# A change to a kernel

A Trainium2 kernel in Tile. Each change is traced through the code before it is run; then its result is given, and at the end why.

## The inputs

From the reference program:

~~~python
D_MODEL = 2048
BATCH = 1
SEQ = 256
DEPTH = 1
GRID_W = 64
CTX_LEN = 256
GLA_HEADS = 8
GLA_DK = 64
GLA_DV = 128
GLA_RANK = 16
GLA_TAU = 16.0
GLA_CHUNK = 64
DIFF_HEADS = 8
DIFF_DQK = 64
DIFF_DV = 128
D_FF = 5632
CONV_W = 3
Q_BLOCK = 128
ROPE_THETA = 10000.0
EPS = 1e-6
GLA_QK = GLA_HEADS * GLA_DK
GLA_V = GLA_HEADS * GLA_DV
DIFF_QK = DIFF_HEADS * 2 * DIFF_DQK
DIFF_V = DIFF_HEADS * DIFF_DV
IN_SIZES = [GLA_QK, GLA_QK, GLA_V, GLA_V, GLA_RANK, GLA_RANK, DIFF_QK, DIFF_QK, DIFF_V]
D_IN = sum(IN_SIZES)
IN_OFFSETS = [int(v) for v in np.cumsum(IN_SIZES)[:-1]]
kernel_name = "hybrid_gla_diffattn_convffn_dit_block"
~~~

The reference program's inputs, by name, type and shape:

~~~text
x: float32 [1, 256, 2048]
c: float32 [1, 2048]
ctx: float32 [1, 256, 2048]
c_ctx: float32 [2048]
w_ada: float32 [1, 2048, 12288]
b_ada: float32 [1, 12288]
norm1_w: float32 [1, 2048]
w_in: float32 [1, 2048, 6176]
w_a_up_f: float32 [1, 16, 512]
b_a_f: float32 [1, 512]
w_a_up_b: float32 [1, 16, 512]
b_a_b: float32 [1, 512]
gla_onorm_w: float32 [1, 128]
diff_qnorm_w: float32 [1, 64]
diff_knorm_w: float32 [1, 64]
lambda_q1: float32 [1, 64]
lambda_k1: float32 [1, 64]
lambda_q2: float32 [1, 64]
lambda_k2: float32 [1, 64]
diff_onorm_w: float32 [1, 128]
w_proj_gla: float32 [1, 1024, 2048]
w_proj_diff: float32 [1, 1024, 2048]
w_gate: float32 [1, 2048, 4096]
b_gate: float32 [1, 4096]
w_out: float32 [1, 2048, 2048]
norm2_w: float32 [1, 2048]
w_up: float32 [1, 2048, 11264]
conv_w: float32 [1, 3, 11264]
conv_b: float32 [1, 11264]
w_down: float32 [1, 5632, 2048]
~~~

## The kernel

This version passes the check below. Parts that the changes do not touch are left out, as marked.

~~~python
import math
from contextlib import ExitStack
import numpy as np
import concourse.bass as bass
import concourse.tile as tile
from concourse import mybir
F32 = mybir.dt.float32
F32R = mybir.dt.float32r
BF16 = mybir.dt.bfloat16
U8 = mybir.dt.uint8
AF = mybir.ActivationFunctionType
ALU = mybir.AluOpType
AX = mybir.AxisListType
PSUM = bass.MemoryType.PSUM
P = 128
D = 2048
T = 256
KT = D // P
HEADS = 8
DK = 64
DV = 128
RANK = 16
NPAIR = HEADS // 2
FF = 5632
FT = FF // P
GRID_W = 64
EPS = 1e-6
LAM_INIT = 0.8 - 0.6 * math.exp(-0.3 * 0)
GQ, GK, GV, GR, GA, DQ, DKO, DVO = 0, 512, 1024, 2048, 3072, 3104, 4128, 5152
LEVELS = [64, 32, 16, 8, 4, 2, 1]
C0 = 480
CR = (HEADS * DV - C0) // 2
NGK = 2
PSH = 4
PSH2 = 4
SCP = (0,1,3,6)
SWW = 32 + C0 + (NGK + 1) * P
UPS = 6
NRM = [(0, 0)] * 2 + [(j, j + 1) for j in range(12)] + [(12, 14), (14, 16)]
_VEC = {}
_o = 0
for _n, _w in [("b_ada", 96), ("norm1", 16), ("norm2", 16), ("ba", 8), ("gonorm", 1), ("qnorm", 1),
               ("knorm", 1), ("donorm", 1), ("b_gate", 32), ("lam", 256), ("conv_w", 3 * 2 * FT),
               ("conv_b", 2 * FT)]:
    _VEC[_n] = (_o, _w)
    _o += _w
NVEC = _o
NV1 = _VEC["lam"][0]
def _cols(w, cols):
    k = w.shape[0]
    return np.ascontiguousarray(w[:, cols].reshape(k // P, P, -1).transpose(1, 0, 2))
def _tiles(w, starts):
    k = w.shape[0]
    return np.ascontiguousarray(
        np.stack([w[:, s:s + P].reshape(k // P, P, P).transpose(1, 0, 2) for s in starts]))
def _vec_tiles(v):
    return v.reshape(-1, P).T
def _lay_out(i):
    a = {}
    x, ctx = np.asarray(i["x"])[0], np.asarray(i["ctx"])[0]
    w_ada = np.asarray(i["w_ada"])[0]
    w_in = np.asarray(i["w_in"])[0]
    both = np.concatenate([x.T, ctx.T], axis=1)
    a["xt"] = np.ascontiguousarray(both.reshape(KT, P, 2 * T).transpose(1, 0, 2))
    c2 = np.stack([np.asarray(i["c"])[0], np.asarray(i["c_ctx"])])
    a["crow"] = c2.reshape(1, 2 * D)
    a["ccol"] = np.ascontiguousarray(c2.reshape(2, KT, P).transpose(2, 1, 0))
    g1 = np.empty((2, KT // 2, P, 2 * D), w_ada.dtype)
    for q, g in np.ndindex(2, KT // 2):
        w = w_ada[:, q * D + 2 * g * P:q * D + 2 * (g + 1) * P]
        if q == 0 or g in SCP:
            g1[q, g] = w.reshape(KT, P, 2 * P).transpose(1, 0, 2).reshape(P, 2 * D)
        else:
            g1[q, g] = w.T.reshape(2, P, D).transpose(1, 0, 2).reshape(P, 2 * D)
    a["w_sh1"], a["w_sc1"] = g1
    a["w_ada"] = np.ascontiguousarray(w_ada[:, 2 * D:].T.reshape(64, P, D))
    sweep = list(range(GA, GA + 32)) + list(range(GV, GV + C0)) + list(range(GK, GK + NGK * P)) + list(range(DKO, DKO + P))
    a["w_sw"] = np.ascontiguousarray(w_in[:, sweep].reshape(KT, P, SWW))
    v1 = [w_in[:, GV + C0 + CR * j:GV + C0 + CR * (j + 1)] for j in range(2)]
    a["w_gv"] = np.ascontiguousarray(np.stack([w.reshape(8, 2, P, CR).transpose(0, 2, 1, 3) for w in v1]))
    v2 = [w_in[:, DVO + 512 * j:DVO + 512 * (j + 1)] for j in range(2)]
    a["w_dv"] = np.ascontiguousarray(np.stack([w.reshape(8, 2, P, 512).transpose(0, 2, 1, 3) for w in v2]))
    starts = ([GK + P * j for j in range(NGK, 4)] + [GQ + P * j for j in range(4)] + [DKO + P * j for j in range(1, 8)]
              + [DQ + P * j for j in range(8)] + [GR + P * j for j in range(8)])
    a["w_in"] = _tiles(w_in, starts)
    a["w_gate"] = _tiles(np.asarray(i["w_gate"])[0], range(0, 2 * D, P))
    pg, pd = np.asarray(i["w_proj_gla"])[0], np.asarray(i["w_proj_diff"])[0]
    a["w_proj"] = _tiles(np.concatenate([pg, pd], axis=0), range(0, D, P))
    a["w_out"] = _tiles(np.asarray(i["w_out"])[0], range(0, D, P))
    w_up = np.asarray(i["w_up"])[0]
    order = [s for j in range(FT) for s in (j * P, FF + j * P)]
    first = np.concatenate([w_up[:, s:s + P] for s in order[:UPS]], axis=1)
    a["w_up0"] = np.ascontiguousarray(first.reshape(KT, P, UPS * P))
    a["w_up"] = _tiles(w_up, order[UPS:])
    a["w_down"] = _tiles(np.asarray(i["w_down"])[0], range(0, D, P))
    wf, wb = np.asarray(i["w_a_up_f"])[0], np.asarray(i["w_a_up_b"])[0]
    wa = np.zeros((32, NPAIR, 2, P), wf.dtype)
    wa[:RANK, :, 0] = wf.reshape(RANK, NPAIR, P)
    wa[RANK:, :, 1] = wb.reshape(RANK, NPAIR, P)
    a["w_a"] = np.tile(wa, (3, 1, 1, 1))
    vec = {
        "b_ada": _vec_tiles(np.asarray(i["b_ada"])[0]),
        "norm1": _vec_tiles(np.asarray(i["norm1_w"])[0]),
# ... lines 104 to 106 left out
        "qnorm": np.tile(np.asarray(i["diff_qnorm_w"])[0], 2)[:, None],
        "knorm": np.tile(np.asarray(i["diff_knorm_w"])[0], 2)[:, None],
# ... lines 109 to 112 left out
        "lam": np.tile(np.concatenate([np.asarray(i[n])[0] for n in
# ... lines 114 to 122 left out
    sign = np.tile(np.repeat([-1.0, 1.0], 16), 2)[:, None]
    cos, sin = np.cos(ang), np.sin(ang) * sign
    rope = np.stack([np.tile(cos, (2, 1)), np.tile(sin, (2, 1))], axis=1)
# ... lines 126 to 133 left out
def layer_kernel(tc, I, out):
    nc = tc.nc
    V, S, G, PE = nc.vector, nc.scalar, nc.gpsimd, nc.tensor
    es = ExitStack()
    with es:
        cp = es.enter_context(tc.tile_pool(name="const", bufs=1))
        st = es.enter_context(tc.tile_pool(name="stream", bufs=1))
        hp = es.enter_context(tc.tile_pool(name="acts", bufs=1))
        ps = es.enter_context(tc.tile_pool(name="psum", bufs=1, space=PSUM))
        def acc_bank(name):
            return ps.tile([P, 512], F32, tag="acc", bufs=4, name=name)
        def aux_bank(name, j=0):
            return ps.tile([P, 512], F32, tag=f"aux{j}", bufs=2, name=name)
        ccol = cp.tile([P, KT, 2], F32, name="ccol")
        ident = cp.tile([P, P], F32, name="ident")
        bones = cp.tile([P, P], F32R, name="bones")
        ones = cp.tile([P, P], F32R, name="ones")
        vec = cp.tile([P, NVEC], F32, name="vec")
        rope = cp.tile([P, 2, T], F32, name="rope")
        masks = cp.tile([P, len(LEVELS), P], U8, name="masks")
        V.memset(ones.bitcast(F32), 1.0)
        epsb = cp.tile([P, 1], F32, name="epsb")
        V.memset(epsb, EPS)
        def vcol(name, j=0, n=1):
            o = _VEC[name][0] + j
            return vec[:, o:o + n]
        def after(later, earlier):
            tc.add_manual_dep(later.ins, earlier.ins.name,
                              mybir.DependencyInfo(mybir.DependencyClass.NoSync, mybir.DependencyReason.DATA),
                              reason="activation table order")
        def act_table(name, earlier):
            t = S.preload_act_table_set(name)
            for e in earlier:
                after(t, e)
            return t
# ... lines 169 to 171 left out
        def flush():
            while later:
                later.pop(0)()
        def split(raw, n):
            hi = st.tile([P, 512], F32R, tag="hi", bufs=4, name="whi")
            lo = st.tile([P, 512], F32R, tag="lo", bufs=4, name="wlo")
            copied[0] = S.copy(hi[:, :n], raw)
            splits[0] += 1
            e = G if splits[1] and splits[0] % splits[1] == 0 else V
            i = e.tensor_tensor(lo[:, :n], raw, hi[:, :n].bitcast(F32), op=ALU.subtract)
            if e is V:
                copied[1] = i
            return hi, lo
        def fetch(src, n):
            raw = st.tile([P, 1024], F32, tag="raw", bufs=4, name="wraw")
            nc.sync.dma_start(raw[:, :n], src)
            return raw
        def split_act(hi, lo, x):
            S.copy(hi, x)
            V.tensor_tensor(lo, x, hi.bitcast(F32), op=ALU.subtract)
        def col_tile(src, acts, b):
            nk = src.shape[1]
            for k0 in range(0, nk, 8):
# ... lines 195 to 198 left out
                for kk in range(kn):
# ... lines 200 to 203 left out
                    sl = slice(kk % 4 * P, (kk % 4 + 1) * P)
                    parts = [(b.rearrange("p (a b) -> p a b", a=2), whi, acts[k]), (b[:, T:], wlo, acts[k][:, 1, :])]
                    last = k == nk - 1
                    for o, w, act in parts[::-1] if last else parts:
                        PE.matmul(o, w[:, sl], act, start=k == 0 and w is whi, stop=last and w is whi)
        def added(dst, b):
            S.copy(dst, b[:, :T])
            V.tensor_tensor(dst, b[:, T:], dst, op=ALU.add)
        def row_tile(o, k, whi, wlo, sl, hi, lo, ts, first, last):
            PE.matmul(o, hi[k][:, ts], whi[:, sl], start=first, stop=False)
            PE.matmul(o, lo[k][:, ts], whi[:, sl], start=False, stop=False)
            PE.matmul(o, hi[k][:, ts], wlo[:, sl], start=False, stop=last)
        def newton_in(v, y, t, table=None):
            i = S.activation(y, v, AF.Ln)
            if table is not None:
                after(i, table)
            exps.append(S.activation(y, y, AF.Exp, scale=-0.5))
            V.tensor_tensor(t, v, y, op=ALU.mult)
            V.tensor_tensor(t, t, y, op=ALU.mult)
            V.scalar_tensor_tensor(y, t, -3.0, y, op0=ALU.add, op1=ALU.mult)
        def newton(pool, v, n, tag, table=None):
            y = pool.tile([P, n], F32, tag=tag + "y", name=tag + "y")
            t = pool.tile([P, n], F32, tag=tag + "t", name=tag + "t")
            newton_in(v[:, :n], y, t, table)
            return y
        exps = []
        A = [hp.tile([P, 2, T], F32R, name=f"A{k}") for k in range(KT)]
        B = [hp.tile([P, 2, T], F32R, tag=f"c{k}", name=f"B{k}") for k in range(KT)]
        C = []
        hl, hc = [([x[:, 1, :] for x in X], [x[:, 0, :] for x in X]) for X in (A, B)]
        def both_tile(b, k, whi, wlo, sl, first, last):
            for j, (hi, lo) in enumerate((hl, hc)):
                o = b[:, j * T:(j + 1) * T]
                PE.matmul(o, whi[:, sl], hi[k], start=first and j == 0, stop=False)
                PE.matmul(o, whi[:, sl], lo[k], start=False, stop=False)
                PE.matmul(o, wlo[:, sl], hi[k], start=False, stop=last and j == 1)
        cb = cp.tile([P, D], F32, name="cb")
        sweep = [acc_bank(f"sweep{j}") for j in range(4)] + [aux_bank(f"sweep{j}", 1 - j // 6) for j in range(4, 7)]
        with tc.tile_pool(name="first", bufs=1) as p1:
            def ada_slot():
                return p1.tile([P, 1024], F32, tag="ada", bufs=17, name="ada")
            rows = [st.tile([P, 1024], F32, tag="raw", bufs=4, name="row")[0:1, :] for _ in range(4)]
            nc.sync.dma_start(ccol, I["ccol"])
            cbc = p1.tile([P, D], F32, name="cbc")
            ccol_s = p1.tile([P, KT, 32], F32, name="ccol_s")
            sel = p1.tile([P, 2], F32, name="sel")
            ada = {}
            def load_ada(g):
                ada[g] = [ada_slot() for _ in range(8)]
                for q in range(8):
                    nc.sync.dma_start(ada[g][q], I["w_sh1" if q < 4 else "w_sc1"][g, :, q % 4 * 1024:(q % 4 + 1) * 1024])
            xt = [ada_slot().rearrange("p (a b) -> p a b", a=2) for _ in range(8)]
            for j in range(8):
                nc.sync.dma_start(xt[j], I["xt"][:, 2 * j:2 * j + 2, :])
            for q in range(4):
                nc.sync.dma_start(rows[q], I["crow"][:, q * 1024:(q + 1) * 1024])
            nc.sync.dma_start(ident, I["ident"])
            nc.sync.dma_start(vec[:, :NV1], I["vec"][:, :NV1])
            load_ada(0)
            for q in range(4):
                G.partition_broadcast((cb if q < 2 else cbc)[:, q % 2 * 1024:(q % 2 + 1) * 1024], rows[q])
            V.memset(ccol_s, 0.0)
            V.tensor_reduce(sel, ident.rearrange("p (a b) -> p b a", a=4)[:, :2, :], axis=AX.X, op=ALU.add)
            silus = [S.activation(ccol_s[:, :, :2], ccol, AF.Silu)]
            silus += [S.activation(t, t, AF.Silu) for t in (cb, cbc)]
            junk = p1.tile([P, 512], BF16, name="junk")
            sc_raw = p1.tile([P, KT, 2, 4], F32, name="sc_raw")
            b1 = p1.tile([P, KT], F32, name="b1")
            nw1 = p1.tile([P, KT], F32, name="nw1")
            quarters = [slice(q * 512, (q + 1) * 512) for q in range(4)]
            def ada_rows(w):
                ab = aux_bank("ab")
                for kk in range(KT):
                    j = 32 * (kk % 4)
                    PE.matmul(ab[j:j + 32, :T], ccol_s[:, kk, :], w[kk // 4][:, kk % 4 * T:(kk % 4 + 1) * T],
                              start=kk < 4, stop=kk >= KT - 4, tile_position=(0, j))
                row = p1.tile([P, T], F32, tag="row", bufs=1, name="row")
                S.copy(row, ab[:, :T])
                ab = aux_bank("abT")
                for u in range(2):
                    PE.matmul(ab[:, 2 * u:2 * u + 2], row[:, u * P:(u + 1) * P], sel, start=True, stop=True)
                return ab
            def shift(g):
                sh = p1.tile([P, 2, 2], F32, tag="sh", bufs=2, name="sh")
                ab = ada_rows(ada[g][:4])
                for u in range(2):
                    S.activation(sh[:, u], ab[:, 2 * u:2 * u + 2], AF.Identity, bias=vcol("b_ada", 2 * g + u))
                return sh
            def scale(g):
                sc = p1.tile([P, 2, 2], F32, tag="sc", bufs=2, name="sc")
                ab = ada_rows(ada[g][4:]) if g in SCP else None
                for u in range(2):
                    k = 2 * g + u
                    if g in SCP:
                        raw = ab[:, 2 * u:2 * u + 2]
                    else:
                        raw = sc[:, u]
                        for q in range(4):
                            w = ada[g][4 + 2 * u + q // 2][:, quarters[q % 2]]
                            V.tensor_tensor_reduce(junk, w, cb[:, quarters[q]], 1.0, 0.0, op0=ALU.mult,
                                                   op1=ALU.add, accum_out=sc_raw[:, k, 0, q:q + 1])
                            prod = p1.tile([P, 512], F32, tag="sq", bufs=3, name="prod")
                            G.tensor_tensor(prod, w, cbc[:, quarters[q]], op=ALU.mult)
                            S.activation(prod, prod, AF.Copy, accum_out=sc_raw[:, k, 1, q:q + 1])
                        V.tensor_reduce(raw, sc_raw[:, k], axis=AX.X, op=ALU.add)
                    V.tensor_scalar(sc[:, u], raw, b1[:, k:k + 1], nw1[:, k:k + 1], op0=ALU.add, op1=ALU.mult)
                return sc
            V.tensor_scalar(b1, vcol("b_ada", 16, 16), 1.0, None, op0=ALU.add)
            V.tensor_scalar(nw1, vcol("norm1", 0, 16), -0.5, None, op0=ALU.mult)
            ss = aux_bank("ss")
            sa = [p1.tile([P, 2 * T], F32, tag=t, name=f"sa_{t}") for t in ("n1y", "n1t")]
            for k in range(KT):
                xk = xt[k // 2][:, k % 2, :]
                if k < 2:
                    S.activation(sa[k], xk, AF.Square)
                    continue
                sq = p1.tile([P, 2 * T], F32, tag="sq", bufs=3, name="sq")
                if k % 4 == 3:
                    G.tensor_tensor(sq, xk, xk, op=ALU.mult)
                else:
                    S.activation(sq, xk, AF.Square)
                V.tensor_tensor(sa[k % 2], sa[k % 2], sq, op=ALU.add)
            V.tensor_tensor(sa[0], sa[0], sa[1], op=ALU.add)
            PE.matmul(ss, ones.bitcast(F32), sa[0], start=True, stop=True)
            v1 = p1.tile([P, 512], F32, tag="sq", bufs=3, name="v1")
            V.tensor_scalar(v1, ss, 1.0 / D, EPS, op0=ALU.mult, op1=ALU.add)
            z1 = newton(p1, v1, 512, "n1", act_table("natural_log_exp_and_others", silus))
            sh0, sc0 = shift(0), scale(0)
            def stage(g, sh, sc):
                for u in range(2):
                    k = 2 * g + u
                    xk = xt[g][:, u, :]
                    (V if k == 0 else G).tensor_tensor(xk, xk, z1, op=ALU.mult)
                    for j, (hi, lo) in enumerate((hl, hc)):
                        xj = xk[:, j * T:(j + 1) * T]
                        S.activation(xj, xj, AF.Identity, bias=sh[:, u, j:j + 1], scale=sc[:, u, j:j + 1])
                        split_act(hi[k], lo[k], xj)
            load_ada(1)
            stage(0, sh0, sc0)
            for k in range(KT):
                if k % 2 == 0 and k // 2 + 1 < KT // 2:
                    if k // 2 + 2 < KT // 2:
                        load_ada(k // 2 + 2)
                    stage(k // 2 + 1, shift(k // 2 + 1), scale(k // 2 + 1))
                raw = fetch(I["w_sw"][k], SWW)
                whi, wlo = split(raw[:, :32 + C0], 32 + C0)
                last = k == KT - 1
                for t in range(4):
                    hi, lo = (hl, hc)[t // 2]
                    row_tile(sweep[t][:, :32 + C0], k, whi, wlo, slice(0, 32 + C0), hi, lo,
                             slice((t % 2) * P, (t % 2 + 1) * P), k == 0, last)
                whi, wlo = split(raw[:, 32 + C0:SWW], SWW - 32 - C0)
                for g in range(3):
                    both_tile(sweep[4 + g], k, whi, wlo, slice(g * P, (g + 1) * P), k == 0, last)
        mraw = st.tile([P, 1024], F32, tag="raw", bufs=4, name="mraw")
        tc.keep_in_program_order(nc.sync.dma_start(mraw, I["masks"].rearrange("p a b -> p (a b)")))
        G.tensor_copy(masks.rearrange("p a b -> p (a b)"), mraw[:, :len(LEVELS) * P])
        G.tensor_copy(bones, mraw[:, len(LEVELS) * P:])
        tc.keep_in_program_order(nc.sync.dma_start(rope, I["rope"]))
        tc.keep_in_program_order(nc.sync.dma_start(vec[:, NV1:], I["vec"][:, NV1:]))
        r2 = es.enter_context(ExitStack())
        p2 = r2.enter_context(tc.tile_pool(name="mix", bufs=1))
        oy = [p2.tile([P, 2 * T + 4], F32, tag=f"oy{p}", name=f"oy{p}")[:, :2 * T] for p in range(NPAIR)]
        gr = [p2.tile([P, 2 * T + 4], F32, tag=f"gr{p}", name=f"gr{p}")[:, :2 * T] for p in range(NPAIR)]
        dk = [p2.tile([P, 2 * T + 4], F32, tag=f"dk{h}", name=f"dk{h}")[:, :2 * T] for h in range(HEADS)]
        def norm_tiles():
            return [tp.tile([P, 512], F32, tag=t, name=t) for t in ("nraw", "nsq", "hny", "hnt")]
        def sums(o, m, sq, halves=None):
            n = sq.shape[1]
            hi, lo = halves or split(sq, n)
            PE.matmul(o, m, hi[:, :n], start=True, stop=False)
            PE.matmul(o, m, lo[:, :n], start=False, stop=True)
        def heads_norm(b, wname, done, o, sq, y, t):
            n = o.shape[1]
            if n == T:
                added(o, b)
                S.activation(sq, o, AF.Square)
            else:
                S.activation(sq, b, AF.Square)
                S.copy(o, b)
            def rest():
                s = acc_bank("hss")
                sums(s[:, :n], bones, sq)
                V.tensor_scalar(sq, s[:, :n], 1.0 / DK, EPS, op0=ALU.mult, op1=ALU.add)
                newton_in(sq, y, t)
                V.scalar_tensor_tensor(o, o, wname, y, op0=ALU.mult, op1=ALU.mult)
                done(o)
            later.append(rest)
        def onormed(pool, dst, ob, w, halves=None):
            raw = pool.tile([P, T], F32, tag="oraw", name="oraw")
            sq = pool.tile([P, T], F32, tag="osq", name="osq")
# ... lines 395 to 402 left out
            v = pool.tile([P, T], F32, tag="osq", name="ov")
# ... lines 404 to 406 left out
        SHUF = [(j + 16) % 32 for j in range(32)]
        def roped(pool, dst, src, bufs=1):
            t = pool.tile([P, T], F32, tag="rt", bufs=bufs, name="rt")
            V.stream_shuffle(t, src, SHUF)
            G.tensor_tensor(t, t, rope[:, 1, :], op=ALU.mult)
            G.tensor_tensor(dst, src, rope[:, 0, :], op=ALU.mult)
            V.tensor_tensor(dst, dst, t, op=ALU.add)
        splits[1] = PSH
        nwt = cp.tile([P, 4], F32, name="nwt")
# ... lines 416 to 418 left out
        ada2 = cp.tile([P, 64, 2], F32, name="ada2")
        adav = cp.tile([P, 64], F32, name="adav")
        ada_at, ada_due, ada_raw, ada_pool = [0], [0.0], [], [st, 1]
        def ada_load():
            j, q = divmod(ada_at[0], 2)
            raw = ada_pool[0].tile([P, 1024], F32, tag="araw", bufs=ada_pool[1], name="araw")
            tc.keep_in_program_order(nc.sync.dma_start(raw, I["w_ada"][j, :, q * 1024:(q + 1) * 1024]))
            ada_raw.append((raw, j, q))
            ada_at[0] += 1
        def ada_dot():
            raw, j, q = ada_raw.pop(0)
            i = V.tensor_tensor_reduce(raw, raw, cb[:, q * 1024:(q + 1) * 1024], 1.0, 0.0, op0=ALU.mult,
                                       op1=ALU.add, accum_out=ada2[:, j, q:q + 1])
            if copied[1] is not None:
                after(i, copied[1])
        def ada_next(n):
            ada_due[0] += n
            while ada_at[0] < min(128, int(ada_due[0])):
                if len(ada_raw) == ada_pool[1]:
                    ada_dot()
                ada_load()
        def ada_buffers(pool, n):
            while ada_raw:
                ada_dot()
            ada_pool[:] = pool, n
        def ada_done(j0):
            assert ada_at[0] >= 2 * (j0 + 16)
            while ada_at[0] - len(ada_raw) < 2 * (j0 + 16):
                ada_dot()
            sl = slice(j0, j0 + 16)
            V.tensor_tensor(adav[:, sl], ada2[:, sl, 0], ada2[:, sl, 1], op=ALU.add)
            V.tensor_tensor(adav[:, sl], adav[:, sl], vcol("b_ada", 32 + j0, 16), op=ALU.add)
        tp = r2.enter_context(tc.tile_pool(name="ntmp", bufs=1))
        with tc.tile_pool(name="gla", bufs=1) as pg:
            gv = pg.tile([P, 4, HEADS * DV], F32, name="gv")
            gaT = pg.tile([96, 4 * P], F32R, name="gaT")
# ... lines 455 to 457 left out
            for t in range(4):
                g3 = pg.tile([P, 3, 32], F32, tag="g3", bufs=2, name="g3")
                V.tensor_copy(g3, sweep[t][:, :32].unsqueeze(1).to_broadcast([P, 3, 32]))
                PE.transpose(gb[:96, t * P:(t + 1) * P], g3.rearrange("p a b -> p (a b)"), ident)
                V.tensor_copy(gv[:, t, :C0], sweep[t][:, 32:32 + C0])
            for p in range(NGK):
                qk[p] = pg.tile([P, 3, T], F32, tag="qk", bufs=2, name="qk")
                S.copy(qk[p][:, 1:3, :].rearrange("p a b -> p (a b)"), sweep[4 + p])
            def dk_done(h, b):
                def keep(o):
                    S.copy(dk[h][:, T:], o[:, T:])
                    roped(tp, dk[h][:, :T], o[:, :T])
                heads_norm(b, nwt[:, 2:3], keep, *norm_tiles())
            dk_done(0, sweep[6])
            flush()
            S.copy(gaT, gb[:96, :])
            V.tensor_tensor(gaT[32:64], gb[32:64, :], gaT[32:64].bitcast(F32), op=ALU.subtract)
            def gv_chunk(j):
                banks = [acc_bank("gvb") for _ in range(4)]
                for q in range(8):
                    raw = fetch(I["w_gv"][j, q].rearrange("p a b -> p (a b)"), 2 * CR)
                    ada_next(0.5)
                    for a in range(2):
                        whi, wlo = split(raw[:, a * CR:(a + 1) * CR], CR)
                        k = 2 * q + a
                        for t in range(4):
                            hi, lo = (hl, hc)[t // 2]
                            row_tile(banks[t][:, :CR], k, whi, wlo, slice(0, CR), hi, lo,
                                     slice((t % 2) * P, (t % 2 + 1) * P), k == 0, k == KT - 1)
                o = C0 + CR * j
                for t in range(4):
                    S.copy(gv[:, t, o:o + CR], banks[t][:, :CR])
            def q_tile(p):
                ada_next(0.5)
                b = acc_bank("gq")
                col_tile(I["w_in"][4 - NGK + p], A, b)
                S.activation(qk[p][:, 0, :], b[:, :T], AF.Copy, scale=DK ** -0.5)
                V.scalar_tensor_tensor(qk[p][:, 0, :], b[:, T:], DK ** -0.5, qk[p][:, 0, :], op0=ALU.mult, op1=ALU.add)
            def k_tile(p):
                ada_next(1)
                qk[p] = pg.tile([P, 3, T], F32, tag="qk", bufs=2, name="qk")
                b = acc_bank("gk")
                col_tile2(I["w_in"][p - NGK], b)
                S.copy(qk[p][:, 1:3, :].rearrange("p a b -> p (a b)"), b)
            def col_tile2(src, b):
                for k0 in range(0, KT, 8):
                    if k0:
                        flush()
                    raw = fetch(src[:, k0:k0 + 8, :].rearrange("p a b -> p (a b)"), 1024)
                    for kk in range(8):
                        if kk % 4 == 0:
                            whi, wlo = split(raw[:, kk * P:(kk + 4) * P], 512)
                        k = k0 + kk
                        both_tile(b, k, whi, wlo, slice(kk % 4 * P, (kk % 4 + 1) * P), k == 0, k == KT - 1)
            def dk_tile(h):
                ada_next(1)
                b = acc_bank("dk")
                col_tile2(I["w_in"][7 - NGK + h], b)
                dk_done(h, b)
            def gr_tile(h):
                ada_next(1)
                b = acc_bank("gr")
                col_tile(I["w_in"][23 - NGK + h], A, b)
                added(gr[h // 2][:, h % 2 * T:(h % 2 + 1) * T], b)
            def gla_pair(p):
                q, kl, kc = qk[p][:, 0, :], qk[p][:, 1, :], qk[p][:, 2, :]
                bfb = pg.tile([P, 2, T], F32, tag="bfb", name="bfb")
                rc = pg.tile([P, 2, T], F32, tag="rc", name="rc")
                wr = pg.tile([96, 2, P], F32, tag="wr", name="wr")
                nc.sync.dma_start(wr, I["w_a"][:, p])
                wa = pg.tile([96, 2, P], F32R, tag="wa", name="wa")
                S.copy(wa, wr)
                V.tensor_tensor(wa[64:96], wr[64:96], wa[64:96].bitcast(F32), op=ALU.subtract)
                for d in range(2):
# ... lines 532 to 534 left out
                    l = pg.tile([P, 512], F32, tag="l", name="l")
                    m = pg.tile([P, 512], F32, tag="m", name="m")
# ... lines 537 to 558 left out
                kn = pg.tile([P, 512], F32, tag="l", name="kn").rearrange("p (a b c) -> p a b c", a=2, b=2)
# ... lines 560 to 568 left out
                state = pg.tile([P, 2, DV], F32, tag="state", name="state")
# ... lines 570 to 572 left out
                bl = pg.tile([P, 4], F32, tag="bl", name="bl")
                V.tensor_scalar(bl[:, 0:1], bfb[:, 0, P - 1:P], 1.0 / 16, None, op0=ALU.mult)
                V.tensor_scalar(bl[:, 1:2], bfb[:, 1, P:P + 1], 1.0 / 16, None, op0=ALU.mult)
                qe = pg.tile([P, 2, T], F32, tag="qe", name="qe")
# ... lines 577 to 581 left out
                at = pg.tile([P, 2, 2, T], F32, tag="at", name="at")
                def score(Q, K, off, take):
                    bs = [aux_bank("sc", j) for j in range(2)]
                    for c in range(2):
                        cq = 1 - c if off else c
                        for j in range(2):
                            PE.matmul(bs[j][:, c * P:(c + 1) * P], K[j * 64:(j + 1) * 64, c * P:(c + 1) * P],
                                      Q[j * 64:(j + 1) * 64, cq * P:(cq + 1) * P], start=True, stop=True)
                    for j in range(2):
                        v = at[:, j].rearrange("p c i -> p (c i)")
                        v = v[:, P:3 * P] if off else v.rearrange("p (a b) -> p a b", b=P)[:, 0:4:3, :]
                        take(v, bs[j][:, :T] if off else bs[j][:, :T].rearrange("p (a b) -> p a b", b=P))
                score(q, kl, False, lambda v, b: S.activation(v, b, AF.Copy, scale=2.0))
                e = pg.tile([P, 2, T], F32, tag="e", bufs=2, name="e")
# ... lines 596 to 601 left out
                for li, m in enumerate(LEVELS):
                    e = pg.tile([P, 2, T], F32, tag="e", bufs=2, name="e")
# ... lines 604 to 652 left out
        with tc.tile_pool(name="diff", bufs=1) as pd:
            dv = pd.tile([P, 4, HEADS * DV], F32, name="dv")
            dq = {}
            lam = pd.tile([P, 4], F32, name="lam")
            lt = pd.tile([P, 64], F32, name="lt")
            for j in range(2):
                V.tensor_tensor_reduce(lt, vcol("lam", 128 * j, 64), vcol("lam", 128 * j + 64, 64), 1.0, 0.0,
                                       op0=ALU.mult, op1=ALU.add, accum_out=lam[:, j:j + 1])
            exps.append(S.activation(lam[:, 0:2], lam[:, 0:2], AF.Exp))
            V.tensor_tensor(lam[:, 2:3], lam[:, 0:1], lam[:, 1:2], op=ALU.subtract)
            V.tensor_scalar(lam[:, 2:3], lam[:, 2:3], LAM_INIT, None, op0=ALU.add)
            def dv_chunk(j):
                banks = [acc_bank("dvb") for _ in range(4)]
                turn = [6, 7, 0, 1, 2, 3, 4, 5] if j else list(range(8))
                for q in turn:
                    if q == turn[1]:
                        flush()
                    raw = fetch(I["w_dv"][j, q].rearrange("p a b -> p (a b)"), 1024)
                    ada_next(1)
                    for a in range(2):
                        whi, wlo = split(raw[:, a * 512:(a + 1) * 512], 512)
                        k = 2 * q + a
                        for t in range(4):
                            hi, lo = (hl, hc)[t // 2]
                            row_tile(banks[t], k, whi, wlo, slice(0, 512), hi, lo, slice((t % 2) * P, (t % 2 + 1) * P),
                                     k == 2 * turn[0], k == 2 * turn[-1] + 1)
                for t in range(4):
                    S.copy(dv[:, t, 512 * j:512 * (j + 1)], banks[t])
            def dq_tile(h):
                ada_next(0.5)
                dq[h] = pd.tile([P, T], F32, tag="dq", bufs=5, name="dq")
                b = aux_bank("dq") if h < 2 else acc_bank("dq")
                col_tile(I["w_in"][15 - NGK + h], A, b)
                heads_norm(b, nwt[:, 1:2], lambda o: roped(pd, dq[h], o, 1),
                           *[t[:, h % 2 * T:(h % 2 + 1) * T] for t in nts])
            qs, ks = {}, {}
            def halves(h):
                qs[h] = pd.tile([P, 2, T], F32R, tag="qs", bufs=2, name="qs")
                split_act(qs[h][:, 0, :], qs[h][:, 1, :], dq[h])
                ks[h] = [hp.tile([P, 512], F32R, tag=f"c{KT - 4 + 2 * (h % 2) + j}", name="ks") for j in range(2)]
                split_act(*ks[h], dk[h])
            pms, pTs = {}, {}
            def scores(h, c):
                pm = []
                bs = [aux_bank("s", m) for m in range(2)]
                for i, j in ((0, 0), (1, 0), (0, 1)):
                    for m in range(2):
                        r = slice(m * 64, (m + 1) * 64)
                        PE.matmul(bs[m], qs[h][r, i, c * P:(c + 1) * P], ks[h][j][r, :], start=i + j == 0, stop=j == 1)
                sm = pd.tile([P, 4], F32, tag="sm", bufs=3, name="sm")
                for m in range(2):
                    V.tensor_reduce(sm[:, m:m + 1], bs[m], axis=AX.X, op=ALU.max)
                    V.tensor_scalar(sm[:, m:m + 1], sm[:, m:m + 1], -(DK ** -0.5), None, op0=ALU.mult)
                    e = pd.tile([P, 512], F32, tag=f"p{m}", bufs=2, name="pe")
# ... lines 707 to 711 left out
            def attend(h, c):
                pm, sm = pms.pop((h, c))
                if c == 0:
                    pTs[h] = pd.tile([P, 4, T], F32, tag="pT", bufs=2, name="pT")
# ... lines 716 to 726 left out
                o = pd.tile([P, T], F32, tag="ob", name="ob")
                osq = pd.tile([P, 2, T], F32R, tag="osqs", name="osqs")
                onormed(pd, o, ob, nwt[:, 3:4], [osq[:, j, :] for j in range(2)])
                yb[h] = p2.tile([P, 2 * T + 4], F32R, tag=f"dk{h}", name=f"yb{h}")[:, :2 * T]
                split_act(yb[h][:, T:], yb[h][:, :T], o)
            gates, ya, yb = {}, {}, {}
            def gate_tile(j):
                ada_next(1)
                b = acc_bank("gate")
                col_tile(I["w_gate"][j], A, b)
                if j == len(C):
                    C.append(hp.tile([P, 2, T], F32, tag=f"c{j}", name=f"C{j}"))
                gates[j] = C[j % KT][:, j // KT, :]
                S.activation(gates[j], b[:, :T], AF.Identity, bias=vcol("b_gate", j))
                V.tensor_tensor(gates[j], b[:, T:], gates[j], op=ALU.add)
# ... lines 742 to 764 left out
        p3 = r2.enter_context(tc.tile_pool(name="merge", bufs=1))
# ... lines 766 to 768 left out
        for p in range(NPAIR):
            e = p3.tile([P, 512], F32, tag="ge", name="ge")
# ... lines 771 to 774 left out
            for j, tag in enumerate((f"oy{p}", f"gr{p}")):
                h = 2 * p + j
                ya[h] = p2.tile([P, 2 * T + 4], F32R, tag=tag, name=f"ya{h}")[:, :2 * T]
                split_act(ya[h][:, T:], ya[h][:, :T], e[:, j * T:(j + 1) * T])
        yap, ybp = [[y[h].rearrange("p (a b) -> p a b", a=2) for h in range(HEADS)] for y in (ya, yb)]
        for c in range(KT):
# ... lines 781 to 787 left out
            for b, j in ((ba, c), (bb, 16 + c)):
                t = p3.tile([P, T], F32, tag="pt", bufs=2, name="pt")
# ... lines 790 to 797 left out
        slots = [f"oy{p}" for p in range(NPAIR)] + [f"gr{p}" for p in range(NPAIR)] + [f"dk{h}" for h in range(HEADS)]
        a2 = cp.tile([P, KT], F32, name="a2")
        def unnormed(k):
            t = p3.tile([P, T + 2], F32, tag="un", bufs=2, name="un")
            V.tensor_scalar(t[:, :T], x1[k], a2[:, k:k + 1], None, op0=ALU.mult)
            G.tensor_copy(t[:, T:], adav[:, 16 + k:17 + k].to_broadcast([P, 2]))
            r = p2.tile([P, 2 * T + 4], F32R, tag=slots[k], name=f"raw{k}")
            raws.append((r[:, :T + 2], r[:, T + 2:]))
            split_act(*raws[k], t)
        half = KT // 2
        for c in range(KT):
# ... lines 809 to 818 left out
            xr = p3.tile([P, T], F32, tag="xr", bufs=2, name="xr")
# ... lines 820 to 826 left out
            sq = p3.tile([P, T], F32, tag="sq2" if c else "sq_sum", bufs=2 if c else 1, name="sq2")
# ... lines 828 to 832 left out
        def norm2():
            ss2 = aux_bank("ss2")
            PE.matmul(ss2[:, :T], ones.bitcast(F32), sq_sum, start=True, stop=False)
            PE.matmul(ss2[:, :T], ones.bitcast(F32), sq, start=False, stop=True)
            v2 = p3.tile([P, T], F32, name="v2")
            V.tensor_scalar(v2, ss2[:, :T], 1.0 / D, EPS, op0=ALU.mult, op1=ALU.add)
            return newton(p3, v2, T, "n2", act_table("natural_log_exp_and_others", sigs))
        def normed(k):
            t = p3.tile([P, T], F32, tag="h2t", bufs=2, name="h2t")
            G.tensor_tensor(t, x1[k], z2, op=ALU.mult)
            b2 = adav[:, 16 + k:17 + k]
            S.activation(A[k][:, 1, :], t, AF.Identity, bias=b2, scale=a2[:, k:k + 1])
            V.tensor_scalar(t, t, a2[:, k:k + 1], b2, op0=ALU.mult, op1=ALU.add)
            V.tensor_tensor(A[k][:, 0, :], t, A[k][:, 1, :].bitcast(F32), op=ALU.subtract)
# ... lines 847 to 870 left out
        with tc.tile_pool(name="ffn", bufs=1) as pf:
# ... lines 872 to 874 left out
            def temp():
                temps[0] += 1
                return C[temps[0] % (KT - UPS)][:, 1, :]
            def conv(b, ct):
                u = temp()
                S.activation(u, b, AF.Identity, bias=vcol("conv_b", ct), scale=vcol("conv_w", 2 * FT + ct))
                V.scalar_tensor_tensor(u[:, 1:], b[:, :T - 1], vcol("conv_w", ct), u[:, 1:],
                                       op0=ALU.mult, op1=ALU.add)
                V.scalar_tensor_tensor(u[:, :T - 1], b[:, 1:], vcol("conv_w", 4 * FT + ct), u[:, :T - 1],
                                       op0=ALU.mult, op1=ALU.add)
                return u
            def gated(j, bg, bv):
                ug = conv(bg, j)
                uv = conv(bv, FT + j)
                after(S.activation(ug, ug, AF.Silu), silu)
                V.tensor_tensor(ug, ug, uv, op=ALU.mult)
                g = pf.tile([P, 2, T], F32R, name=f"g{j}")
                split_act(g[:, 1, :], g[:, 0, :], ug)
                gs.append(g)
# ... lines 894 to 912 left out
def kernel(**inputs):
# ... lines 914 to 917 left out
    I = {n: nc.dram_tensor(f"in_{n}", a.shape, mybir.dt.from_np(a.dtype), kind="ExternalInput").ap()
         for n, a in arrays.items()}
    out = nc.dram_tensor("out_yt", (D, T), F32, kind="ExternalOutput").ap()
# ... lines 921 to 926 left out
~~~

## The check

Each version is built for the chip and then run in the instruction-level simulator with its race detector on. The run must end, and the outputs must be finite and agree with the reference within bounds. A version can fail by a data race, a semaphore race, a deadlock, NaN or inf, wrong values, a read of memory that it has not written, or a refusal by the build. The simulator fills memory that was never written with NaN and refuses most reads of bytes that still belong to an earlier tile. Tile gives a tile its slot at its first write; tiles of one tag take their slots in the order in which the code first writes them, while other ready work may be reordered; a deadlock over slots is found when the kernel is built. The race detector takes semaphore waits and drains, with what follows from them, as order. Queue order serves between TensorE's matmuls and transposes, except in the row-tile case below; on another engine it does not order a compute instruction's write after an earlier compute instruction's read, whatever the distance. It also counts as data races, when nothing orders them, two engines on one PSUM bank and 32-partition quadrant, reads included; two matmuls from different row tiles of one tiling mode into one bank and quadrant; and two Pool instructions in which different Q7 cores both read or both write the same 16 partitions, the cores being counted from each operand's start partition. A wait on an engine's compute instruction covers its earlier compute instructions. Most reads of SBUF or PSUM bytes last written under another tensor's name are refused, padding included.

## Change 1, to the kernel above

~~~diff
--- before.py
+++ after.py
@@ -33,9 +33,9 @@
 NGK = 2
 PSH = 4
 PSH2 = 4
-SCP = (0,1,3,6)
 SWW = 32 + C0 + (NGK + 1) * P
 UPS = 6
+SLOTS = 20
 NRM = [(0, 0)] * 2 + [(j, j + 1) for j in range(12)] + [(12, 14), (14, 16)]
 _VEC = {}
 _o = 0
@@ -63,15 +63,11 @@
     both = np.concatenate([x.T, ctx.T], axis=1)
     a["xt"] = np.ascontiguousarray(both.reshape(KT, P, 2 * T).transpose(1, 0, 2))
     c2 = np.stack([np.asarray(i["c"])[0], np.asarray(i["c_ctx"])])
-    a["crow"] = c2.reshape(1, 2 * D)
     a["ccol"] = np.ascontiguousarray(c2.reshape(2, KT, P).transpose(2, 1, 0))
     g1 = np.empty((2, KT // 2, P, 2 * D), w_ada.dtype)
     for q, g in np.ndindex(2, KT // 2):
         w = w_ada[:, q * D + 2 * g * P:q * D + 2 * (g + 1) * P]
-        if q == 0 or g in SCP:
-            g1[q, g] = w.reshape(KT, P, 2 * P).transpose(1, 0, 2).reshape(P, 2 * D)
-        else:
-            g1[q, g] = w.T.reshape(2, P, D).transpose(1, 0, 2).reshape(P, 2 * D)
+        g1[q, g] = w.reshape(KT, P, 2 * P).transpose(1, 0, 2).reshape(P, 2 * D)
     a["w_sh1"], a["w_sc1"] = g1
     a["w_ada"] = np.ascontiguousarray(w_ada[:, 2 * D:].T.reshape(64, P, D))
     sweep = list(range(GA, GA + 32)) + list(range(GV, GV + C0)) + list(range(GK, GK + NGK * P)) + list(range(DKO, DKO + P))
@@ -227,12 +223,12 @@
             newton_in(v[:, :n], y, t, table)
             return y
         exps = []
-        A = [hp.tile([P, 2, T], F32R, name=f"A{k}") for k in range(KT)]
-        B = [hp.tile([P, 2, T], F32R, tag=f"c{k}", name=f"B{k}") for k in range(KT)]
-        C = []
-        hl, hc = [([x[:, 1, :] for x in X], [x[:, 0, :] for x in X]) for X in (A, B)]
+        A, B, C = [], [], []
+        (hl, ll), (hc, lc) = H = ([], []), ([], [])
+        def spare(k, j, name):
+            return hp.tile([P, 512], F32, tag=f"{'ac'[j]}{k}", name=name)
         def both_tile(b, k, whi, wlo, sl, first, last):
-            for j, (hi, lo) in enumerate((hl, hc)):
+            for j, (hi, lo) in enumerate(H):
                 o = b[:, j * T:(j + 1) * T]
                 PE.matmul(o, whi[:, sl], hi[k], start=first and j == 0, stop=False)
                 PE.matmul(o, whi[:, sl], lo[k], start=False, stop=False)
@@ -241,120 +237,139 @@
         sweep = [acc_bank(f"sweep{j}") for j in range(4)] + [aux_bank(f"sweep{j}", 1 - j // 6) for j in range(4, 7)]
         with tc.tile_pool(name="first", bufs=1) as p1:
             def ada_slot():
-                return p1.tile([P, 1024], F32, tag="ada", bufs=17, name="ada")
-            rows = [st.tile([P, 1024], F32, tag="raw", bufs=4, name="row")[0:1, :] for _ in range(4)]
-            nc.sync.dma_start(ccol, I["ccol"])
-            cbc = p1.tile([P, D], F32, name="cbc")
+                return p1.tile([P, 1024], F32, tag="ada", bufs=SLOTS, name="ada")
             ccol_s = p1.tile([P, KT, 32], F32, name="ccol_s")
             sel = p1.tile([P, 2], F32, name="sel")
+            nc.sync.dma_start(ccol, I["ccol"])
+            nc.sync.dma_start(ident, I["ident"])
+            xt = []
+            for j in range(12):
+                if j < 8:
+                    xt.append(spare(8 + j // 2, j % 2, "x"))
+                    nc.sync.dma_start(xt[-1], I["xt"][:, j, :])
+                else:
+                    x = ada_slot().rearrange("p (a b) -> p a b", a=2)
+                    nc.sync.dma_start(x, I["xt"][:, 2 * j - 8:2 * j - 6, :])
+                    xt += [x[:, 0, :], x[:, 1, :]]
+                if j == 0:
+                    nc.sync.dma_start(vec[:, :NV1], I["vec"][:, :NV1])
             ada = {}
             def load_ada(g):
-                ada[g] = [ada_slot() for _ in range(8)]
+                ada[g] = [ada_slot() for q in range(8)]
                 for q in range(8):
                     nc.sync.dma_start(ada[g][q], I["w_sh1" if q < 4 else "w_sc1"][g, :, q % 4 * 1024:(q % 4 + 1) * 1024])
-            xt = [ada_slot().rearrange("p (a b) -> p a b", a=2) for _ in range(8)]
-            for j in range(8):
-                nc.sync.dma_start(xt[j], I["xt"][:, 2 * j:2 * j + 2, :])
-            for q in range(4):
-                nc.sync.dma_start(rows[q], I["crow"][:, q * 1024:(q + 1) * 1024])
-            nc.sync.dma_start(ident, I["ident"])
-            nc.sync.dma_start(vec[:, :NV1], I["vec"][:, :NV1])
             load_ada(0)
-            for q in range(4):
-                G.partition_broadcast((cb if q < 2 else cbc)[:, q % 2 * 1024:(q % 2 + 1) * 1024], rows[q])
             V.memset(ccol_s, 0.0)
             V.tensor_reduce(sel, ident.rearrange("p (a b) -> p b a", a=4)[:, :2, :], axis=AX.X, op=ALU.add)
             silus = [S.activation(ccol_s[:, :, :2], ccol, AF.Silu)]
-            silus += [S.activation(t, t, AF.Silu) for t in (cb, cbc)]
-            junk = p1.tile([P, 512], BF16, name="junk")
-            sc_raw = p1.tile([P, KT, 2, 4], F32, name="sc_raw")
+            logs = act_table("natural_log_exp_and_others", silus)
+            for q in range(4):
+                b = acc_bank("cbb")
+                for u in range(4):
+                    PE.matmul(b[:, u * P:(u + 1) * P], ccol_s[:, 4 * q + u, 0:1].to_broadcast([P, P]), ident,
+                              start=True, stop=True)
+                V.tensor_copy(cb[:, q * 512:(q + 1) * 512], b)
             b1 = p1.tile([P, KT], F32, name="b1")
             nw1 = p1.tile([P, KT], F32, name="nw1")
-            quarters = [slice(q * 512, (q + 1) * 512) for q in range(4)]
             def ada_rows(w):
                 ab = aux_bank("ab")
                 for kk in range(KT):
                     j = 32 * (kk % 4)
                     PE.matmul(ab[j:j + 32, :T], ccol_s[:, kk, :], w[kk // 4][:, kk % 4 * T:(kk % 4 + 1) * T],
                               start=kk < 4, stop=kk >= KT - 4, tile_position=(0, j))
-                row = p1.tile([P, T], F32, tag="row", bufs=1, name="row")
+                row = p1.tile([P, T], F32, tag="row", bufs=2, name="row")
                 S.copy(row, ab[:, :T])
+                return row
+            def ada_cols(row):
                 ab = aux_bank("abT")
                 for u in range(2):
                     PE.matmul(ab[:, 2 * u:2 * u + 2], row[:, u * P:(u + 1) * P], sel, start=True, stop=True)
                 return ab
-            def shift(g):
+            def shift(g, row):
                 sh = p1.tile([P, 2, 2], F32, tag="sh", bufs=2, name="sh")
-                ab = ada_rows(ada[g][:4])
+                ab = ada_cols(row)
                 for u in range(2):
-                    S.activation(sh[:, u], ab[:, 2 * u:2 * u + 2], AF.Identity, bias=vcol("b_ada", 2 * g + u))
+                    V.tensor_scalar(sh[:, u], ab[:, 2 * u:2 * u + 2], vcol("b_ada", 2 * g + u), None, op0=ALU.add)
                 return sh
-            def scale(g):
+            def scale(g, row):
                 sc = p1.tile([P, 2, 2], F32, tag="sc", bufs=2, name="sc")
-                ab = ada_rows(ada[g][4:]) if g in SCP else None
+                ab = ada_cols(row)
                 for u in range(2):
                     k = 2 * g + u
-                    if g in SCP:
-                        raw = ab[:, 2 * u:2 * u + 2]
-                    else:
-                        raw = sc[:, u]
-                        for q in range(4):
-                            w = ada[g][4 + 2 * u + q // 2][:, quarters[q % 2]]
-                            V.tensor_tensor_reduce(junk, w, cb[:, quarters[q]], 1.0, 0.0, op0=ALU.mult,
-                                                   op1=ALU.add, accum_out=sc_raw[:, k, 0, q:q + 1])
-                            prod = p1.tile([P, 512], F32, tag="sq", bufs=3, name="prod")
-                            G.tensor_tensor(prod, w, cbc[:, quarters[q]], op=ALU.mult)
-                            S.activation(prod, prod, AF.Copy, accum_out=sc_raw[:, k, 1, q:q + 1])
-                        V.tensor_reduce(raw, sc_raw[:, k], axis=AX.X, op=ALU.add)
-                    V.tensor_scalar(sc[:, u], raw, b1[:, k:k + 1], nw1[:, k:k + 1], op0=ALU.add, op1=ALU.mult)
+                    V.tensor_scalar(sc[:, u], ab[:, 2 * u:2 * u + 2], b1[:, k:k + 1], nw1[:, k:k + 1],
+                                    op0=ALU.add, op1=ALU.mult)
                 return sc
-            V.tensor_scalar(b1, vcol("b_ada", 16, 16), 1.0, None, op0=ALU.add)
-            V.tensor_scalar(nw1, vcol("norm1", 0, 16), -0.5, None, op0=ALU.mult)
-            ss = aux_bank("ss")
-            sa = [p1.tile([P, 2 * T], F32, tag=t, name=f"sa_{t}") for t in ("n1y", "n1t")]
+            sa = [spare(j, 0, "sa") for j in range(2)]
             for k in range(KT):
-                xk = xt[k // 2][:, k % 2, :]
+                xk = xt[k]
                 if k < 2:
                     S.activation(sa[k], xk, AF.Square)
                     continue
-                sq = p1.tile([P, 2 * T], F32, tag="sq", bufs=3, name="sq")
-                if k % 4 == 3:
+                sq = spare(k % 6, 1, "sq")
+                if k % 4 == 3 and k < KT - 1:
                     G.tensor_tensor(sq, xk, xk, op=ALU.mult)
                 else:
                     S.activation(sq, xk, AF.Square)
                 V.tensor_tensor(sa[k % 2], sa[k % 2], sq, op=ALU.add)
+            V.tensor_scalar(b1, vcol("b_ada", 16, 16), 1.0, None, op0=ALU.add)
+            V.tensor_scalar(nw1, vcol("norm1", 0, 16), -0.5, None, op0=ALU.mult)
+            ss = aux_bank("ss")
             V.tensor_tensor(sa[0], sa[0], sa[1], op=ALU.add)
             PE.matmul(ss, ones.bitcast(F32), sa[0], start=True, stop=True)
-            v1 = p1.tile([P, 512], F32, tag="sq", bufs=3, name="v1")
+            v1 = p1.tile([P, 512], F32, name="v1")
             V.tensor_scalar(v1, ss, 1.0 / D, EPS, op0=ALU.mult, op1=ALU.add)
-            z1 = newton(p1, v1, 512, "n1", act_table("natural_log_exp_and_others", silus))
-            sh0, sc0 = shift(0), scale(0)
+            z1 = p1.tile([P, 512], F32, name="z1")
+            newton_in(v1, z1, spare(12, 0, "zt"), logs)
+            sh0 = shift(0, ada_rows(ada[0][:4]))
+            sc0 = scale(0, ada_rows(ada[0][4:]))
             def stage(g, sh, sc):
                 for u in range(2):
                     k = 2 * g + u
-                    xk = xt[g][:, u, :]
-                    (V if k == 0 else G).tensor_tensor(xk, xk, z1, op=ALU.mult)
-                    for j, (hi, lo) in enumerate((hl, hc)):
+                    xk = xt[k]
+                    for X, Y, (hi, lo) in zip((A, B), "ac", H):
+                        X.append(hp.tile([P, 2, T], F32R, tag=f"{Y}{k}", name=f"{Y}{k}"))
+                        hi.append(X[k][:, 1, :])
+                        lo.append(X[k][:, 0, :])
+                    for j, (hi, lo) in enumerate(H):
                         xj = xk[:, j * T:(j + 1) * T]
-                        S.activation(xj, xj, AF.Identity, bias=sh[:, u, j:j + 1], scale=sc[:, u, j:j + 1])
-                        split_act(hi[k], lo[k], xj)
+                        V.scalar_tensor_tensor(xj, xj, sc[:, u, j:j + 1], z1[:, j * T:(j + 1) * T],
+                                               op0=ALU.mult, op1=ALU.mult)
+                        S.activation(hi[k], xj, AF.Identity, bias=sh[:, u, j:j + 1])
+                        V.scalar_tensor_tensor(lo[k], xj, sh[:, u, j:j + 1], hi[k].bitcast(F32),
+                                               op0=ALU.add, op1=ALU.subtract)
             load_ada(1)
             stage(0, sh0, sc0)
-            for k in range(KT):
-                if k % 2 == 0 and k // 2 + 1 < KT // 2:
-                    if k // 2 + 2 < KT // 2:
-                        load_ada(k // 2 + 2)
-                    stage(k // 2 + 1, shift(k // 2 + 1), scale(k // 2 + 1))
-                raw = fetch(I["w_sw"][k], SWW)
-                whi, wlo = split(raw[:, :32 + C0], 32 + C0)
-                last = k == KT - 1
+            raws1 = {}
+            def sweep_split(k):
+                raws1[k] = raw = fetch(I["w_sw"][k], SWW)
+                return split(raw[:, :32 + C0], 32 + C0), split(raw[:, 32 + C0:SWW], SWW - 32 - C0)
+            def sweep_rows(k, whi, wlo):
                 for t in range(4):
-                    hi, lo = (hl, hc)[t // 2]
+                    hi, lo = H[t // 2]
                     row_tile(sweep[t][:, :32 + C0], k, whi, wlo, slice(0, 32 + C0), hi, lo,
-                             slice((t % 2) * P, (t % 2 + 1) * P), k == 0, last)
-                whi, wlo = split(raw[:, 32 + C0:SWW], SWW - 32 - C0)
+                             slice((t % 2) * P, (t % 2 + 1) * P), k == 0, k == KT - 1)
+            def sweep_cols(k, whi, wlo):
                 for g in range(3):
-                    both_tile(sweep[4 + g], k, whi, wlo, slice(g * P, (g + 1) * P), k == 0, last)
+                    both_tile(sweep[4 + g], k, whi, wlo, slice(g * P, (g + 1) * P), k == 0, k == KT - 1)
+            for g in range(KT // 2):
+                more = g + 1 < KT // 2
+                k = 2 * g
+                if more:
+                    row = ada_rows(ada[g + 1][:4])
+                first, second = sweep_split(k)
+                sweep_rows(k, *first)
+                if more:
+                    sh = shift(g + 1, row)
+                    row = ada_rows(ada[g + 1][4:])
+                sweep_cols(k, *second)
+                if more:
+                    sc = scale(g + 1, row)
+                    if g + 2 < KT // 2:
+                        load_ada(g + 2)
+                    stage(g + 1, sh, sc)
+                first, second = sweep_split(k + 1)
+                sweep_rows(k + 1, *first)
+                sweep_cols(k + 1, *second)
         mraw = st.tile([P, 1024], F32, tag="raw", bufs=4, name="mraw")
         tc.keep_in_program_order(nc.sync.dma_start(mraw, I["masks"].rearrange("p a b -> p (a b)")))
         G.tensor_copy(masks.rearrange("p a b -> p (a b)"), mraw[:, :len(LEVELS) * P])
@@ -481,7 +496,7 @@
                         whi, wlo = split(raw[:, a * CR:(a + 1) * CR], CR)
                         k = 2 * q + a
                         for t in range(4):
-                            hi, lo = (hl, hc)[t // 2]
+                            hi, lo = H[t // 2]
                             row_tile(banks[t][:, :CR], k, whi, wlo, slice(0, CR), hi, lo,
                                      slice((t % 2) * P, (t % 2 + 1) * P), k == 0, k == KT - 1)
                 o = C0 + CR * j
@@ -673,7 +688,7 @@
                         whi, wlo = split(raw[:, a * 512:(a + 1) * 512], 512)
                         k = 2 * q + a
                         for t in range(4):
-                            hi, lo = (hl, hc)[t // 2]
+                            hi, lo = H[t // 2]
                             row_tile(banks[t], k, whi, wlo, slice(0, 512), hi, lo, slice((t % 2) * P, (t % 2 + 1) * P),
                                      k == 2 * turn[0], k == 2 * turn[-1] + 1)
                 for t in range(4):
~~~

### Trace

1. Hunks in order.
- Constants: `SCP` out, `SLOTS = 20`.
- `_lay_out`: `crow` out; every `w_sc1` group takes the column layout.
- `A`, `B` start empty; `spare` makes [128,512] F32 tiles in `hp` (bufs 1) under tags `a0..a15`, `c0..c15`.
- Pool `first`: tag `ada` 17→20 slots; `xt[0..7]` in spares, `xt[8..15]` in four `ada` slots.
- `cb` built by matmuls into banks `cbb`, tag `acc`.
- `ada_rows`/`ada_cols` split, `row` bufs 2; `shift` moves to VectorE; `scale` always through PE.
- `sa`, `sq`, `zt` become spares; `z1` via `newton_in`.
- `stage` creates `A[k]`, `B[k]` on tags `a{k}`, `c{k}`, with new arithmetic.
- Sweep loop regrouped by g; two later hunks rename `(hl, hc)` to `H`.

2. Layout and loads. With j<8, `xt[j]` takes tag a8, c8, a9, c9, a10, c10, a11, c11 and loads k = j. With j=8 the slice is `8:10`, with j=11 it is `14:16`, so `xt[8..15]` hold k = 8..15. The column layout puts k at columns k·256..k·256+255 of 4096; `w[kk // 4][:, kk % 4 * T:...]` reads just that in 1024-wide quarters. Indices agree for both halves.

3. `cbb` against tag `acc` (bufs 4). `sweep[0..3]` are created earlier, but a slot is given at the first write. The four `cbb` tiles are written first in code order, each released after `V.tensor_copy(cb[...], b)`; `sweep[0..3]` are first written in `sweep_rows(0)` and take those freed slots. No cycle: the copies need only `ccol_s` and `ident`.

4. Value of `cb`. The stationary operand is `ccol_s[:, 4q+u, 0:1]` broadcast to [128,128], so lhsT[p,m] = silu(c[k·128+p]); out[m,n] = Σp lhsT[p,m]·ident[p,n] = silu(c[k·128+n]) on every partition m, stored at `cb` column q·512+u·128+n = k·128+n. That equals the removed broadcast plus Silu. Does `start=True` on each of four matmuls in one bank spoil earlier columns? The Trainium skill, "PSUM — Partial Sum Buffer", states that the flag clears bits and leaves data, and nothing accumulates here. The operand is F32 in SBUF with step 0 along the free dim; whether a step-0 stationary operand is accepted, the Trainium skill does not say. This stays an open risk of refusal. `ccol_s` is written by the memset and the Silu before the read.

5. Tags a and c, first-write order.
- a0, a1: `sa[0]`, `sa[1]`, then `A[0]`, `A[1]`. `sa[0]` is released after the `ss` matmul, which precedes `z1`, which `stage(0)` needs anyway.
- c0..c5: `sq` with k%6: k=2→c2, 5→c5, 6→c0, 7→c1, 8→c2, 15→c3. Each `sq` is read once by the add, so k=8 waits only for the add of k=2. `B[0..5]` follow after all adds.
- a12: `zt`, released inside `newton_in`; `A[12]` comes at `stage(6)`.
- a8..c11: `xt[0..7]` are last read in `stage(0..3)`; `A[8]`, `B[8]` are first written in `stage(4)`, `A[11]`, `B[11]` in `stage(5)`. Does any stage write into the tag of its own input? `stage(3)` reads c11 while writing a7, c7, so none does.
All sizes are 2 KiB, equal to [128,2,256] F32R. Later tiles `ks`, `C` on `c{j}` come after `B` as before.

6. Tag `ada`, 20 slots. Four x tiles plus `ada[0]` and `ada[1]` make 4+8+8 = 20. The x tiles stay until `stage(4..7)`. At g=0, `load_ada(2)` needs the eight slots of `ada[0]`, freed by the `ada_rows` calls of `sh0`, `sc0`. At g=3, `load_ada(5)` needs those of `ada[3]`, read during g=2. At g=5, `load_ada(7)` is the last. Could the sync queue block on a slot ahead of a DMA that frees it? Each load is traced after the matmuls that free its slots, and those depend on `load_ada` DMAs traced earlier. The count closes with no slot to spare and no cycle.

7. PSUM `aux0` (bufs 2), `aux1` (bufs 2). `1 - j // 6` gives aux1 for `sweep[4]`, `sweep[5]` and aux0 for `sweep[6]`. Before the loop `ss`, `ab`, `abT`, `ab`, `abT` rotate on aux0, each released by its reader. At g=0: `ab` (copied to `row`, released), `abT` in `shift`, `ab`, then `sweep[6]` is first written in `sweep_cols(0)` and holds one slot to the end. After that `abT`, `ab`, `abT`, `ab` alternate in one slot. Is any of them held across the next one's write? `ab` is released by `S.copy(row, ab[:, :T])`, `abT` by the two VectorE `tensor_scalar` reads. At g=1 the new `ab` waits for the reads in `scale(1)`, which need a slot of `sc` (bufs 2): `sc0` holds one, the other is free. At g=3 `scale(4)` needs the slot of `sc` for group 2, released by `stage(2)` in g=1, and `sh` behaves alike. `row`: the scale row is written after `shift` has traced its read of the shift row, and two slots cover it. Only PE and VectorE touch `abT`, ordered as write then read.

8. `hi`, `lo` split operands. `sweep_split` takes two `hi` and two `lo` tiles of four slots; widths are 32+480 = 512 and 896−512 = 384. Both pairs are consumed in the same half-trip, before the next two but one are written. The ScalarE copy for trip k+1 waits on matmuls of trip k−1, whose inputs come from an earlier `stage`. Sound.

9. Arithmetic of `stage`. Old: h = (x·z1)·sc + sh, hi = round(h), lo = h − hi. New: xj = (x·sc)·z1; hi = xj + sh rounded to F32R by the activation; lo = (xj + sh) − hi. The factor −0.5 of the Newton step remains in `nw1`. Columns 0..255 are x with `sc[:, u, 0]`, 256..511 context with `sc[:, u, 1]`, matching `sel` columns 0 and 1. `hi[k]` is `X[k][:, 1, :]`, `lo[k]` is `X[k][:, 0, :]`, as `col_tile` reads them. Both halves are written under the new name before the PE reads them. The scalar `scalar_tensor_tensor` inputs all lie in SBUF from partition 0; `tensor_scalar` in `shift` has one PSUM input. `A[k]` exists before use: `sweep_rows(2g)` reads `hi[2g]`, appended in `stage(g)` during the trip before.

10. Removed blocks and neighbours. The partition broadcasts, `junk`, `prod`, `sc_raw` go with all their readers; no manual semaphore is involved. The table load `logs` follows the single Silu; Square and Identity run after it and before Ln, which keeps `after(i, table)`. In-place VectorE writes of `xj` follow the `sq` reads by dependence on the same tile. The remaining Pool squares (k = 3, 7, 11) use all partitions from 0, each core on its own sixteen.

11. SBUF. Pool `first` before: `ada` 68 KiB, `cbc` 8, `ccol_s` 2, `junk` 1, `sc_raw` 0.5, `row` 1, `n1y`/`n1t` 4, `sq` 6, about 90.5 KiB. After: 80 + 2 + `row` 2 + `v1` 2 + `z1` 2 = 88 KiB plus small tiles. It shrinks; `hp` keeps 32 tiles of 2 KiB.

12. The kernel's tail, parts of `col_tile` and the FFN are left out; the printed `normed` writes `A[k]` in place, the same tile objects.

13. Weighing. No slot cycle, stale read or wrong index follows from the printed lines. The riskiest new access is the broadcast stationary operand of step 4, whose values close at `V.tensor_copy(cb[:, q * 512:(q + 1) * 512], b)` but whose legality is open; next comes the reuse of a8..c11, closed by `stage(3)` preceding `stage(4)`. The version is expected to pass.

Verdict before the run: it passes the check (chance of passing: 70 in 100).

### Result

The version passed the check.

## Why change 1 passed

A near version deadlocked:

~~~text
DeadlockException: Deadlock detected!
Tile sq_167 (needed by I-168, InstActivation from kernel.py::312) is waiting for a slot of tag 'a1' of pool 'acts' (bufs=1); all of that tag's slots are held by sa_164.
Tile ada_395 (needed by I-403, InstDMACopy from kernel.py::260) is waiting for a slot of tag 'ada' (without tag= or offset=, a tile's tag is its name) of pool 'first' (bufs=20); all of that tag's slots are held by ada_109, ada_111, ada_113, ada_115, ada_117, ada_118, ada_119, ada_120, ada_121, ada_122, ada_123, ada_124, ada_273, ada_274, ada_275, ada_276, ada_277, ada_278, ada_279, ada_280.
[cut]
~~~

From that version to this one:

~~~diff
--- before.py
+++ after.py
@@ -306,5 +306,5 @@
                     S.activation(sa[k], xk, AF.Square)
                     continue
-                sq = spare(k // 2, k % 2, "sq") if k < 8 else spare(k // 2 - 4, k % 2, "sq") if k > 9 else spare(k - 8, 1, "sq")
+                sq = spare(k % 6, 1, "sq")
                 if k % 4 == 3 and k < KT - 1:
                     G.tensor_tensor(sq, xk, xk, op=ALU.mult)
~~~

The tight place is the reuse of one-slot tags in pool `acts`. The rule comes from the message and the check: a tag with bufs=1 gives its slot at the first write and keeps it until the holder's last access. `sa = [spare(j, 0, "sa") for j in range(2)]` holds a0 until the `ss` matmul and a1 until `V.tensor_tensor(sa[0], sa[0], sa[1], op=ALU.add)`, both after the whole loop of squares. No `sq` may therefore use a0 or a1.

`sq = spare(k % 6, 1, "sq")` keeps every `sq` on c0..c5, which nothing else holds before `stage(0)`. Each `sq` is freed by its one add, so k=8 waits only for the add of k=2.

The near version had `spare(k // 2, k % 2, "sq")` for k < 8. At k=2 that is `spare(1, 0, "sq")`, tag a1. The message shows it: `sq_167` waits for tag 'a1', held by `sa_164`. That holder is freed only by the final add, which needs `sa[0]` complete, which needs this `sq`. The `ada_395` line is likely a consequence: all 20 slots stay held while the first phase is stuck. Tile found the cycle while building, so no program existed. The passing version ran in the simulator only; a chip run is not run.

The trace in hindsight. Step 5 decided it: it placed `sa` on a0, a1 and every `sq` on c0..c5, the separation that the near version broke. Steps 6 and 7 counted the other slots correctly (4+8+8 = 20).

Step 5 is true, though one reason is incomplete: "`stage(3)` reads c11 while writing a7, c7". `xt[7]` on c11 is read at k=7 of `stage(3)`, which writes a6, c6, a7, c7; the words cover only k=7, and the conclusion stands.

Step 10 is false in saying that Identity runs "before Ln": `shift` moved to VectorE, and the first Identity activation is now in `stage`, where its input `xj` needs `z1`, which comes after Ln. Step 6's "no slot to spare" overstates the tightness: `load_ada(1)` is traced after both `ada_rows` calls on `ada[0]`, and `load_ada(g + 2)` after both on `ada[g + 1]`, so each load can wait for slots that those matmuls free. Neither changes the verdict.

Step 4's open doubt is settled for the build and the simulator: the step-0 stationary operand was accepted; on a chip, not run. Step 12 named left-out lines without guessing, and step 9's remark on `col_tile` rested on its printed part.

To carry over. When scratch tiles borrow bufs=1 tags through an index formula, evaluate the tag for every loop trip and confirm that none equals the tag of a tile, such as an accumulator, that is first written earlier and whose last read depends on that scratch tile.
